# A change to a kernel

A Trainium2 kernel in Tile. Each change is traced through the code before it is run; then its result is given, and at the end why.

## The inputs

From the reference program:

~~~python
D_MODEL = 1024
BATCH = 1
SEQ = 1024
DEPTH = 1
DEC_BATCH = 8
DEC_SEQ = 1
PAST_LEN = 8192
PAGE_SIZE = 128
EXPAND = 2
D_INNER = EXPAND * D_MODEL
HEAD_DIM = 64
N_HEADS = D_INNER // HEAD_DIM
N_GROUPS = 8
HEADS_PER_GROUP = N_HEADS // N_GROUPS
D_STATE = 128
CONV_WIDTH = 4
CONV_DIM = D_INNER + 2 * N_GROUPS * D_STATE
CHUNK = 128
POOL_DIM = D_MODEL
POOL_WINDOWS = (2, 4, 8, 16)
N_POOL_GROUPS = len(POOL_WINDOWS)
POOL_GROUP_DIM = POOL_DIM // N_POOL_GROUPS
POOL_BUF = max(POOL_WINDOWS) - 1
D_FF = -(-8 * D_MODEL // (3 * 256)) * 256
IN_WIDTHS = (D_INNER, CONV_DIM, N_HEADS, POOL_DIM, D_MODEL, D_MODEL)
IN_DIM = sum(IN_WIDTHS)
EPS = 1e-6
kernel_name = 'hybrid_ssd_pool_gated_decoder_step'
_drawn_inputs = setup_inputs
def setup_inputs(seed: int = 0) -> dict:
    key = jax.random.key(seed)
    ks = jax.random.split(key, 24)
    f32 = jnp.float32
    nrm = lambda k, s, sc: jax.random.normal(k, s, f32) * sc
    gain = lambda k, n: 1.0 + nrm(k, (DEPTH, n), 0.05)
    dt0 = jnp.exp(jax.random.uniform(ks[10], (DEPTH, N_HEADS), f32, np.log(1e-3), np.log(1e-1)))
    return {
        'x_prompt': nrm(ks[0], (BATCH, SEQ, D_MODEL), 1.0),
        'x_sample': nrm(ks[1], (DEC_BATCH, DEC_SEQ, D_MODEL), 1.0),
        'state_conv': nrm(ks[2], (DEPTH, DEC_BATCH, CONV_WIDTH - 1, CONV_DIM), 1.0),
        'state_ssm': nrm(ks[3], (DEPTH, DEC_BATCH, N_HEADS, HEAD_DIM, D_STATE), 0.1),
        'state_pool': nrm(ks[4], (DEPTH, DEC_BATCH, POOL_BUF, POOL_DIM), 1.0),
        'norm_mix_pre': gain(ks[5], D_MODEL),
        'norm_mix_post': gain(ks[6], D_MODEL),
        'norm_ffn_pre': gain(ks[7], D_MODEL),
        'norm_ffn_post': gain(ks[8], D_MODEL),
        'w_in': nrm(ks[9], (DEPTH, D_MODEL, IN_DIM), D_MODEL ** -0.5),
        'conv_w': nrm(ks[11], (DEPTH, CONV_WIDTH, CONV_DIM), CONV_WIDTH ** -0.5),
        'conv_b': nrm(ks[12], (DEPTH, CONV_DIM), 0.01),
        'dt_bias': dt0 + jnp.log(-jnp.expm1(-dt0)),
        'a_log': jnp.log(jax.random.uniform(ks[13], (DEPTH, N_HEADS), f32, 1.0, 16.0)),
        'd_skip': 1.0 + nrm(ks[14], (DEPTH, N_HEADS), 0.1),
        'ssm_norm': gain(ks[15], D_INNER),
        'w_pool_group': nrm(ks[16], (DEPTH, N_POOL_GROUPS, POOL_GROUP_DIM, POOL_GROUP_DIM), POOL_GROUP_DIM ** -0.5),
        'pool_scale': 1.0 + nrm(ks[17], (DEPTH, POOL_DIM), 0.1),
        'w_branch_a': nrm(ks[18], (DEPTH, D_INNER, D_MODEL), D_INNER ** -0.5),
        'w_branch_b': nrm(ks[19], (DEPTH, POOL_DIM, D_MODEL), POOL_DIM ** -0.5),
        'w_out': nrm(ks[20], (DEPTH, D_MODEL, D_MODEL), D_MODEL ** -0.5),
        'w_ffn_in': nrm(ks[21], (DEPTH, D_MODEL, 2 * D_FF), D_MODEL ** -0.5),
        'w_ffn_out': nrm(ks[22], (DEPTH, D_FF, D_MODEL), D_FF ** -0.5),
    }
def setup_inputs(seed=0):
    import zlib
    import numpy as np
    out = dict(_drawn_inputs(seed))
    spreads = {}
    factors = {'conv_b': 3.791}
    for name, (base, spread) in spreads.items():
        noise = np.random.default_rng([zlib.crc32(name.encode()), seed]).standard_normal(out[name].shape)
        drawn = base * np.exp(spread * noise) if base else spread * noise
        out[name] = __import__('jax').numpy.asarray(drawn.astype(out[name].dtype))
    for name, factor in factors.items():
        out[name] = (out[name] * factor).astype(out[name].dtype)
    return out
~~~

## The kernel

This version passes the check below. Parts that the changes do not touch are left out, as marked.

~~~python
from contextlib import ExitStack
import concourse.bass as bass
import concourse.tile as tile
from concourse import mybir
from concourse.masks import make_identity
from concourse._compat import with_exitstack
F32 = mybir.dt.float32
F32R = mybir.dt.float32r
AF = mybir.ActivationFunctionType
ALU = mybir.AluOpType
AX = mybir.AxisListType
PSUM = bass.MemoryType.PSUM
DRAM = bass.MemoryType.DRAM
P = 128
SEQ = 1024
NS = 8
T = SEQ + NS
W = T // 3
KT = 8
TH = [slice(i * W, (i + 1) * W) for i in range(3)]
G = 8
R = 4
NCH = 8
EPS = 1e-6
UW = 1060
# ... lines 26 to 29 left out
TOK = (0, 128, 216)
LTH = (slice(0, 384), slice(384, 768), slice(768, T))
# ... lines 32 to 34 left out
Q = T // 4
QS = [slice(i * Q, (i + 1) * Q) for i in range(4)]
TOKQ = (0, 128, 130)
FILL = 4
UNITS = [u for i in range(FILL, NFF) for u in [(i, (0, 1))] + [(i - FILL, (1,))] * (i < 2 * FILL)]
PRODS = (("pj", "B11"), ("Sy", "B21"), ("pj", "T2"), ("T", "T1"), ("Sy", "B22"), ("pj", "T3"), ("pj", "T4"))
# ... lines 41 to 51 left out
PAIRS = ("ga0 u2 z0 u3 ga1 x0 z1 x1 b0 z2 c0 ga2 x2 z3 x3 z4 b1 c1 ga3 x4 z5 x5 gb0 b2 z6 c2 gb1 x6 x7 z7 b3 gb2 c3 gb3").split()
# ... lines 53 to 56 left out
PP_GSSM, PP_PSC, PP_CB, PP_CW, PP_D = 32, 48, 56, 88, 216
NPP = 232
WZ, WX, WB, WC, WU, WGA, WGB = 0, 16, 32, 40, 48, 56, 64
def schedule(main, side, at, extra=(), run=None):
    for n, _ in enumerate(main):
        for i, m in enumerate(extra):
            if m == n:
                run(i)
        for _ in range(at.count(n)):
            next(side, None)
    for _ in side:
        pass
def interleave(main, side, steps):
    for n, _ in enumerate(main):
        for _ in range(int((n + 1) * steps) - int(n * steps) if side is not None else 0):
            if next(side, StopIteration) is StopIteration:
                side = None
                break
    if side is not None:
        for _ in side:
            pass
@with_exitstack
def layer_kernel(ctx: ExitStack, tc: tile.TileContext, xT, wi, wdt, wpool, wbr, wo, wfi,
                 wff, wfo, pp, rows, prevc, prevp, sssm,
                 yT, o_conv, o_ssmp, o_ssms, o_poolp, o_pools):
    nc = tc.nc
    sync, act, dve, pool, pe = nc.sync, nc.scalar, nc.vector, nc.gpsimd, nc.tensor
    const = ctx.enter_context(tc.tile_pool(name="const", bufs=1))
    rp = ctx.enter_context(tc.tile_pool(name="rp", bufs=NR))
    wp = ctx.enter_context(tc.tile_pool(name="wp", bufs=2))
    dram = ctx.enter_context(tc.tile_pool(name="scr", bufs=1, space=DRAM))
    ps_ctx = ExitStack()
    ps = [ps_ctx.enter_context(tc.tile_pool(name="ps", bufs=2, space=PSUM))]
    xp_ctx = ExitStack()
# ... lines 91 to 98 stand in the diff
    def pair_base(name):
        kind = name.rstrip("0123456789")
        return {"ga": WGA, "gb": WGB, "u": WU, "x": WX, "z": WZ, "b": WB, "c": WC}[kind] + 2 * int(name[len(kind):])
    def want(key, src, n=1024, eng=dve, rows_=False, raw=None):
        plan.append((key, src if len(src.shape) == 2 else src.rearrange("p k c -> p (k c)"), n, eng, rows_, raw))
    def plan_weights():
        for blk in range(4):
            want(("in", WU + blk), wi[WU + blk], eng=pool if blk == 1 else dve)
        want(("pool", 0), wpool[0], 512)
        for n, name in enumerate(PAIRS):
            for i in range(2):
# ... lines 110 to 112 left out
        for s in range(3):
            for ob in range(KT):
                want(("br", s, ob), wbr[s, ob], eng=dve if s == 2 else pool)
        for i, (order, kept) in enumerate(WOUT):
# ... lines 117 to 122 left out
        for j, _ in UNITS:
# ... lines 124 to 129 left out
    def w_dma():
        i = stage["nd"]
        if i < len(plan):
            _, src, n, _, _, kind = plan[i]
            if kind == "big":
                raw = big(n, "wu")
            elif kind == "xp":
                raw = xp.tile([P, T], F32, name="wu", tag="x")[:, :n]
            else:
                raw = wp.tile([P, n], F32, name="wr", tag="wr", bufs=2)
            sync.dma_start(out=raw, in_=src)
            stage["raw"].append(raw)
            stage["nd"] += 1
    def w_split():
        i = stage["ns"]
        if i < len(plan) and plan[i][5] is None:
            _, _, n, eng, rows_, _ = plan[i]
            raw = stage["raw"].pop(0)
            if rows_:
                wh, wl = row(n, F32R, "wh"), row(n, F32R, "wl")
            else:
                wh = wp.tile([P, n], F32R, name="wh", tag="wh", bufs=2)
                wl = wp.tile([P, n], F32R, name="wl", tag="wl", bufs=2)
            act.copy(out=wh, in_=raw)
# ... lines 154 to 157 left out
    def load_w(*key):
# ... lines 159 to 164 left out
        return stage["split"].pop(i)
    def load_raw(*key):
# ... lines 167 to 170 left out
        raw = stage["raw"].pop(0)
        w_dma()
        return raw
    x_rows = [xp.tile([P, T], F32, name="xrow", tag="x") if k < 4 else row(name="xrow") for k in range(KT)]
    def load_x(th):
        for k in range(KT):
            sync.dma_start(out=x_rows[k][:, TH[th]], in_=xT[:, k, TH[th]])
# ... lines 178 to 186 left out
    act.dma_start(out=rbc, in_=rows.unsqueeze(0).broadcast_to([P, 64]))
# ... lines 188 to 191 left out
    eps4 = const.tile([P, 1], F32, name="eps4")
    dve.memset(eps4, 4 * EPS)
    ones = const.tile([P, P], F32, name="ones")
    dve.memset(ones, 1.0)
    ident = const.tile([P, P], F32, name="ident")
    make_identity(nc, ident)
    tri = const.tile([P, P], F32, name="tri")
    pool.affine_select(out=tri, in_=ones, pattern=[[1, P]], compare_op=ALU.is_ge, fill=0.0, base=0,
# ... lines 200 to 205 left out
    def pcol(base, i):
        return ppt[:, base + i:base + i + 1]
# ... lines 208 to 211 left out
    def sum_cols(bk, src, toks=TOK, c0=0):
        for i, off in enumerate(toks):
            pe.matmul(bk[:, c0 + i:c0 + i + 1], src[:, off:off + P], ones[:, 0:1], start=True, stop=True)
    def rstd_diag(bk, scale, epst, n=3):
        a = const.tile([P, 6], F32, name="na", tag="na", bufs=2)[:, :n]
        r = const.tile([P, 6], F32, name="nr", tag="nr", bufs=2)[:, :n]
        t = const.tile([P, 6], F32, name="nt", tag="nt", bufs=2)[:, :n]
        act.activation(out=r, in_=bk[:, 0:n], func=AF.Sqrt, scale=scale, bias=epst)
        dve.tensor_scalar(out=a, in0=bk[:, 0:n], scalar1=scale, scalar2=epst, op0=ALU.mult, op1=ALU.add)
        dve.reciprocal(out=r, in_=r)
        dve.tensor_tensor(out=t, in0=r, in1=r, op=ALU.mult)
        dve.scalar_tensor_tensor(out=t, in0=t, scalar=-0.5, in1=a, op0=ALU.mult, op1=ALU.mult)
        dve.scalar_tensor_tensor(out=r, in0=t, scalar=1.5, in1=r, op0=ALU.add, op1=ALU.mult)
        dgs = []
        dr = row(n * P, name="dg")
        for i in range(n):
            dg = dr[:, i * P:(i + 1) * P]
            dve.tensor_scalar(out=dg, in0=ident, scalar1=r[:, i:i + 1], scalar2=None, op0=ALU.mult)
            dgs.append(dg)
        return dgs
    def rstd_spread(dgs, toks=TOK, fence=None):
        ob = bank("T")
        for i, off in enumerate(toks):
            lo = toks[1] + P - off if i == 2 else 0
            mm = pe.matmul(ob[:, off + lo:off + P], ones, dgs[i][:, lo:P], start=True, stop=True)
        if fence is not None:
            fence.append(mm.ins)
        return ob[:, :toks[2] + P]
    def rstd_bank(bk, scale, eps):
        return rstd_spread(rstd_diag(bk, scale, eps))
    xh = [None] * KT
    xl = [None] * KT
    def in_squares(th):
        sacc = row(W, name="sacc0")
        for k in range(KT):
            if k == 0:
                act.activation(out=sacc, in_=x_rows[k][:, TH[th]], func=AF.Square)
            else:
                sq = row(W, name="sq")
                act.activation(out=sq, in_=x_rows[k][:, TH[th]], func=AF.Square)
                (pool if th else dve).tensor_tensor(out=sacc, in0=sacc, in1=sq, op=ALU.add)
        return sacc
    def in_rstd(sacc):
        bk = bank("T")
        sum_cols(bk, sacc)
        return rstd_diag(bk, 1.0 / 1024, eps1)
    def in_scale(th, rB):
        los = []
        sl = TH[th]
        for k in range(KT):
            if th == 0:
                xh[k] = row(dt=F32R, name="xh")
                xl[k] = row(dt=F32R, name="xl")
            with tc.issue_after(los[k - 2]) if k >= 2 else ExitStack():
                dve.scalar_tensor_tensor(out=x_rows[k][:, sl], in0=x_rows[k][:, sl], scalar=pcol(PP_G1, k),
                                         in1=rB, op0=ALU.mult, op1=ALU.mult)
            hi = act.copy(out=xh[k][:, sl], in_=x_rows[k][:, sl])
            lo = dve.tensor_tensor(out=xl[k][:, sl], in0=x_rows[k][:, sl], in1=xh[k][:, sl], op=ALU.subtract)
            los.append(lo.ins)
# ... lines 271 to 273 left out
    def in_units(wts, th, mids=()):
        pts = [bank("pj")[:, :W] for _ in wts]
        for k in range(KT):
            bs = slice(k * P, (k + 1) * P)
            for pt, (wh, wl) in zip(pts, wts):
                last = mm3(pt, wh[:, bs], wl[:, bs], xh[k][:, TH[th]], xl[k][:, TH[th]], k == 0, k == KT - 1)
# ... lines 280 to 283 left out
    def in_unit(wt, th):
        return in_units([wt], th)[0]
    def load_in(blk):
        return load_w("in", blk)
    s_yb = dram.tile([KT, P, T], F32, name="s_yb")
# ... lines 289 to 291 left out
    def pool_proj(gi, first=False):
# ... lines 293 to 299 left out
        def evac(kb, th, pt):
            act.copy(out=us[kb][:, 16 + th * W:16 + (th + 1) * W], in_=pt)
# ... lines 302 to 325 left out
    def pool_group(gi, us):
        w = 2 << gi
        ds = []
        for kb in range(2):
            blk = 2 * gi + kb
            U = us[kb]
# ... lines 332 to 340 left out
            a, st, i = U, 1, 0
# ... lines 342 to 369 left out
    def pool_mix(gi, dh, dl, wts=None):
        wh, wl = wts or load_w("pool", gi)
        for ob in range(2):
            blk = 2 * gi + ob
            yb = row(name="yb")
# ... lines 375 to 381 left out
    dtT = const.tile([P, 9, 32], F32, name="dtT")
    wend = const.tile([P, 8, 32], F32, name="wend")
    acT = const.tile([P, 8, 32], F32, name="acT")
    cd = const.tile([P, 8, 32], F32, name="cd")
    dts = const.tile([P, 2, P], F32, name="dts")
    s_ac = dram.tile([8, 32, P], F32, name="s_ac")
    s_ea = dram.tile([8, 32, P], F32, name="s_ea")
# ... lines 389 to 404 left out
        return act.copy(out=d4[:, TH[th]], in_=pt[:, :W]).ins
    def dt_phase(cp):
        pd = bank("T")
        for c in range(9):
            cs = slice(c * P, (c + 1) * P) if c < 8 else slice(T - P, T)
            pe.matmul(pd[:, c * 32:(c + 1) * 32], d4[:, cs], id4, start=True, stop=True)
        x3 = row(288, name="dx")
        xv = x3.rearrange("p (c h) -> p c h", h=32)
# ... lines 413 to 446 left out
        act.copy(out=acf, in_=b1[:, 0:256])
# ... lines 448 to 475 left out
        for r2 in range(2):
# ... lines 477 to 515 left out
    s_z = dram.tile([16, P, T], F32, name="s_z")
# ... lines 517 to 520 left out
    def prep1(i):
# ... lines 522 to 543 left out
        w = wp.tile([P, 1024], F32R, name=n_, tag=n_, bufs=2)
        act.copy(out=w[:, a_], in_=src)
        dve.tensor_tensor(out=w[:, b_], in0=src, in1=w[:, a_], op=ALU.subtract)
        ring1.append(w)
    def two_(ap):
        return ap.rearrange("p (b c) -> p b c", b=2)
    def pair_rows(name):
        if name[0] in "uxbc":
            o = 16 if name[0] == "u" else 3
            rs = [row(UW, name="U") for _ in range(2)]
            for r_ in rs:
                pool.memset(r_[:, 0:o], 0.0)
        else:
            o = 0
            rs = [row(name="Z" if name[0] == "z" else "gt") for _ in range(2)]
# ... lines 559 to 561 left out
    for n, name in enumerate(PAIRS):
        items1 += [(name, pi) for pi in range(7)]
        if n in MIXES:
            items1.append(("m", MIXES[n]))
    def product1(i):
        name, pi = items1[i]
        if name == "m":
            w = ring1.pop(0)
            gi, hl = pend.pop(0)
# ... lines 571 to 576 left out
        w = ring1.pop(0)
# ... lines 578 to 581 left out
        for b_ in range(2):
            cs = slice(b_ * Q, b_ * Q + Q)
            o = pt[:, b_ * 512:b_ * 512 + Q]
            for k in range(4):
                h, l = operand1(PROD1[pi], k)
                wh_, wl_ = w[:, k * P:(k + 1) * P], w[:, 512 + k * P:512 + (k + 1) * P]
                pe.matmul(o, wh_, h[:, cs], start=first and k == 0, stop=False, skip_group_check=True)
                pe.matmul(o, wh_, l[:, cs], start=False, stop=False, skip_group_check=True)
                pe.matmul(o, wl_, h[:, cs], start=False, stop=k == 3, skip_group_check=True)
        v = pt.rearrange("p (b c) -> p b c", b=2)[:, :, :Q]
        if pi == 0:
            act.copy(out=q22, in_=v)
        elif pi == 1:
            dve.tensor_tensor(out=q12, in0=q22, in1=v, op=ALU.add)
        elif pi == 2:
            act.copy(out=q11, in_=v)
        elif pi == 3:
            dve.tensor_tensor(out=q22, in0=q12, in1=v, op=ALU.add)
        elif pi == 4:
            dve.tensor_tensor(out=q22, in0=q22, in1=v, op=ALU.add)
        elif pi == 5:
# ... lines 603 to 605 left out
    def conv(U, S, cb):
# ... lines 607 to 609 left out
        act.activation(out=S[:, :CW], in_=U[:, 0:CW], func=AF.Identity, scale=tap(0), bias=hcw[:, cb:cb + 1])
        for k in range(1, 4):
            dve.scalar_tensor_tensor(out=S[:, :CW], in0=U[:, k:k + CW], scalar=tap(k), in1=S[:, :CW], op0=ALU.mult, op1=ALU.add)
            if k < 3:
                yield
        act.activation(out=U[:, 0:CW], in_=S[:, :CW], func=AF.Tanh)
        yield
        dve.scalar_tensor_tensor(out=S[:, :CW], in0=U[:, 0:CW], scalar=1.0, in1=S[:, :CW], op0=ALU.add, op1=ALU.mult)
    def spots(U):
        return U[:, SOFF:SOFF + 32].rearrange("p (b k) -> p b k", k=4)
    def finish_pair(name, rs):
        kind = name.rstrip("0123456789")
        n = int(name[len(kind):])
        if kind == "u":
            pend.append((n, pool_split(pool_group(n, rs))))
        elif kind in "xbc":
            if kind == "x":
                src = [(n, 2), (n, 3)]
                cbs, dst = (2 * n, 2 * n + 1), s_x
            else:
                src = [(2 * n, "bc".index(kind)), (2 * n + 1, "bc".index(kind))]
                cbs = tuple((16 if kind == "b" else 24) + 2 * n + j for j in range(2))
                dst = s_b if kind == "b" else s_c
            pv_ = const.tile([P, 2, NS, 3], F32, name="pvx", tag="pvx", bufs=1)
            cs_ = const.tile([P, 2, 27], F32, name="csx", tag="csx", bufs=1)
            nw = const.tile([P, 2, NS], F32, name="nwx", tag="nwx", bufs=1)
            for j in range(2):
                sync.dma_start(out=pv_[:, j], in_=prevc[src[j][0]][:, src[j][1]])
            for j in (1, 0):
                U = rs[j]
                pool.tensor_copy(out=nw[:, j], in_=U[:, 3 + SEQ:3 + T])
                pool.tensor_copy(out=spots(U)[:, :, 0:3], in_=pv_[:, j])
                pool.tensor_copy(out=spots(U)[:, :, 3], in_=nw[:, j])
                pool.tensor_copy(out=cs_[:, j].rearrange("p (b k) -> p b k", k=3),
                                 in_=U[:, SEQ - 1:SEQ + 35].rearrange("p (b k) -> p b k", k=4)[:, :, 1:4])
                S = row(UW, name="S")
                yield from conv(U, S, cbs[j])
                sync.dma_start(out=dst[2 * n + j], in_=S[:, :CW])
                if j:
                    yield
            for j in range(2):
                sync.dma_start(out=o_conv[src[j][0]][:, src[j][1]], in_=cs_[:, j])
            yield
        elif kind == "z":
            for j in (1, 0):
                t = row(name="tz")
                act.activation(out=t, in_=rs[j], func=AF.Tanh, scale=0.5)
                yield
                dve.scalar_tensor_tensor(out=rs[j], in0=t, scalar=1.0, in1=rs[j], op0=ALU.add, op1=ALU.mult)
                sync.dma_start(out=s_z[2 * n + j], in_=rs[j])
                yield
        else:
            for j in (1, 0):
                act.activation(out=rs[j], in_=rs[j], func=AF.Tanh, scale=0.5)
                sync.dma_start(out=(s_ga if kind == "ga" else s_gb)[2 * n + j], in_=rs[j])
                yield
# ... lines 666 to 674 left out
    ps_ctx.close()
    ps_ctx = ExitStack()
    ps[0] = ps_ctx.enter_context(tc.tile_pool(name="ps1", bufs=2, space=PSUM))
    x_rows.clear()
    pend = [(1, pool_split(pool_group(1, us1)))]
# ... lines 680 to 682 left out
    def step_tail():
        while tails and next(tails[0], StopIteration) is StopIteration:
            tails.pop(0)
    s_y = dram.tile([16, P, T], F32, name="s_y")
    s_bc = dram.tile([G, 2, NS * P], F32, name="s_bc")
    SRC = ([s_yb[k] for k in range(8)], [s_y[k] for k in range(8)], [s_y[8 + k] for k in range(8)])
    ops = [[None] * 8 for _ in range(3)]
# ... lines 690 to 693 left out
    def split_op(s, k):
        r_ = raws.pop((s, k))
        h = row(dt=F32R, name="qh")
        l = row(dt=F32R, name="ql")
        if s == 0:
            act.copy(out=h, in_=r_)
            dve.tensor_tensor(out=l, in0=r_, in1=h, op=ALU.subtract)
        else:
            gain = pcol(PP_GSSM, 8 * s - 8 + k)
            act.activation(out=h, in_=r_, func=AF.Copy, scale=gain)
            dve.scalar_tensor_tensor(out=l, in0=r_, scalar=gain, in1=h, op0=ALU.mult, op1=ALU.subtract)
        ops[s][k] = (h, l)
    for i, (name, pi) in enumerate(items1):
# ... lines 707 to 710 left out
        if i == len(items1) - 6:
            t2.clear()
# ... lines 713 to 715 left out
        elif i == len(items1) - 3:
# ... lines 717 to 720 left out
        elif i == len(items1) - 2:
            t43.clear()
            for k in range(4, 7):
                split_op(0, k)
                fetch(0, k + 1)
        if name != "m" and pi == 6:
            tails.append(finish_pair(name, pair["rows"]))
            if name == PAIRS[1]:
                dt_phase2(an)
    while tails:
        step_tail()
    pair.clear()
    xp_ctx.close()
# ... lines 734 to 753 stand in the diff
            grp[g][key] = row(UW, name="S" + key)
            sync.dma_start(out=grp[g][key][:, :CW], in_=src)
    def b4x(ap, n):
# ... lines 757 to 903 stand in the diff
    mh = [None] * 8
    ml = [None] * 8
    s_ma = dram.tile([KT, P, T], F32, name="s_ma")
    s_mb = dram.tile([KT, P, T], F32, name="s_mb")
    def part(rows_, name, q4, k):
        i = q4 * 2 + k // 4
        if rows_[i] is None:
            rows_[i] = row(dt=F32R, name=name)
        return rows_[i][:, k % 4 * Q:k % 4 * Q + Q]
    def branch(s):
        for ob in range(KT):
            wh, wl = load_w("br", s, ob)
            if s == 2:
                gt, ma, mb = (big(name=n_) for n_ in ("gl", "ma", "mb"))
                for r_, d_ in ((gt, s_ga), (ma, s_ma), (mb, s_mb)):
                    sync.dma_start(out=r_, in_=d_[ob])
                sls = QS
            else:
                gt = row(name="gl")
                if s == 0:
# ... lines 924 to 933 stand in the diff
                    pts[i] = bank("pj")[:, :sl.stop - sl.start]
                bs = slice(k * P, (k + 1) * P)
                h, l = ops[s][k]
                mm3(pts[i], wh[:, bs], wl[:, bs], h[:, sl], l[:, sl], k == 0, k == 7)
            def evac(i):
                sl, pt = sls[i], pts[i]
                g_ = gt[:, sl]
                if s == 0:
                    dve.scalar_tensor_tensor(out=g_, in0=g_, scalar=1.0, in1=pt, op0=ALU.add, op1=ALU.mult)
                elif s == 1:
                    act.copy(out=g_, in_=pt)
                else:
                    m_ = ma[:, sl]
                    dve.tensor_tensor(out=m_, in0=m_, in1=pt, op=ALU.add)
                    dve.scalar_tensor_tensor(out=g_, in0=g_, scalar=1.0, in1=rBs[:, sl], op0=ALU.add, op1=ALU.mult)
                    dve.tensor_tensor(out=m_, in0=m_, in1=g_, op=ALU.mult)
                    pool.tensor_tensor(out=m_, in0=m_, in1=mb[:, sl], op=ALU.add)
# ... lines 951 to 958 stand in the diff
                    if ob == KT - 1:
                        ops[s][k] = None
                        if k == 0:
                            fetch(s + 1, 0)
# ... lines 963 to 969 stand in the diff
                yield
            else:
# ... lines 972 to 992 stand in the diff
    xr = {}
    keep = {}
    H2 = 2 * Q
    def chunk(c):
        return slice(c * H2, (c + 1) * H2)
    def load_xr(c):
        xr[c] = []
        for i in range(4):
            r_ = row(name="xr")
            sync.dma_start(out=r_.rearrange("p (o t) -> p o t", o=2), in_=xT[:, 2 * i:2 * i + 2, chunk(c)])
            xr[c].append(r_)
    def sq_add(src, sl, first, eng=pool):
        if first:
            act.activation(out=sacc[:, sl], in_=src, func=AF.Square)
        else:
            q = big(sl.stop - sl.start, "sq")
            act.activation(out=q, in_=src, func=AF.Square)
            eng.tensor_tensor(out=sacc[:, sl], in0=sacc[:, sl], in1=q, op=ALU.add)
    def sum_diag(c):
        bk = bank("T")
        for p in range(2):
            sum_cols(bk, sacc[:, QS[2 * c + p]], TOKQ, 3 * p)
        return rstd_diag(bk, 1.0 / 1024, eps1, 6)
    def spread(dgs):
        return [rstd_spread(dgs[3 * p:3 * p + 3], TOKQ) for p in range(2)]
    def wout_pass(c):
        order, kept = WOUT[c]
        for i, ob in enumerate(order):
            wh, wl = keep.pop(ob) if ob in keep else load_w("wo", c, ob)
# ... lines 1022 to 1025 left out
            dst = mo[c][ob // 2][:, ob % 2 * H2:ob % 2 * H2 + H2]
            for p in range(2):
                pt = bank("pj")[:, :Q]
                for k in range(KT):
                    bs = slice(k * P, (k + 1) * P)
                    mm3(pt, wh[:, bs], wl[:, bs], part(mh, "", 2 * c + p, k), part(ml, "", 2 * c + p, k),
                        k == 0, k == KT - 1)
                act.copy(out=dst[:, QS[p]], in_=pt)
                sq_add(dst[:, QS[p]], QS[2 * c + p], i == 0, dve if i == KT - 1 or WSQ[2 * c + p] else pool)
                yield
    B = [{}, {}]
    def operand(c, name, k):
        if name in ("B11", "B12"):
            rs, o = B[c][name], k
        elif name in ("B22", "B21"):
            rs, o = B[c]["B2"][k // 2], k % 2 * 2 + (name == "B22")
        else:
            rs, o = B[c]["T"][k // 2 * 2 + (name in ("T2", "T4"))], k % 2 + 2 * (name in ("T3", "T4"))
        return tuple(r_[:, o * Q:(o + 1) * Q] for r_ in rs)
    def pair(name):
        return row(dt=F32R, name=name + "h"), row(dt=F32R, name=name + "l")
    def post_norm(c):
        dgs = sum_diag(c)
        yield
        rb = spread(dgs)
        for i in range(4):
            r_ = mo[c][i]
            for o in range(2):
                for p in range(2):
                    ap = r_[:, (2 * o + p) * Q:(2 * o + p + 1) * Q]
                    dve.scalar_tensor_tensor(out=ap, in0=ap, scalar=pcol(PP_GPOST, 2 * i + o), in1=rb[p],
# ... lines 1057 to 1062 left out
            yield
        del xr[c]
        dgs = sum_diag(c)
        yield
        rb = spread(dgs)
        B[c].update(B11=pair("b11"), B2=[pair("b2") for _ in range(2)], T=[pair("bt") for _ in range(4)])
        if c == 0:
            B[c]["B12"] = pair("b12")
# ... lines 1071 to 1074 left out
        def split(h, l, src, eng=dve):
            act.copy(out=h, in_=src)
            eng.tensor_tensor(out=l, in0=src, in1=h, op=ALU.subtract)
        def norm(i):
            for o in range(2):
                for p in range(2):
                    ap = mo[c][i][:, (2 * o + p) * Q:(2 * o + p + 1) * Q]
                    dve.scalar_tensor_tensor(out=ap, in0=ap, scalar=pcol(PP_GFFN, 2 * i + o), in1=rb[p],
                                             op0=ALU.mult, op1=ALU.mult)
        for i in range(2):
            norm(i)
            for name, p in (("B11", 0), ("B12", 1)):
                if name in B[c]:
                    split(two(B[c][name][0], i), two(B[c][name][1], i), halves(i, p))
        yield
        for i in range(2):
            norm(2 + i)
            split(*B[c]["B2"][i], mo[c][2 + i])
        yield
        ts = {}
        for n, (i, j) in enumerate(((0, 0), (0, 1), (1, 0), (1, 1)) if c == 0 else ((0, 0), (1, 0), (0, 1), (1, 1))):
            if j == 0:
                ts[i] = (big(name="tt"), big(name="tt"))
            ta, tb = (two(r_, j) for r_ in ts[i])
            if j == 0:
                dve.tensor_tensor(out=ta, in0=halves(i, 1), in1=halves(i, 0), op=ALU.subtract)
                dve.tensor_tensor(out=tb, in0=halves(2 + i, 1), in1=ta, op=ALU.subtract)
            else:
                dve.tensor_tensor(out=ta, in0=halves(2 + i, 1), in1=halves(i, 1), op=ALU.subtract)
                dve.tensor_tensor(out=tb, in0=halves(2 + i, 0), in1=two(ts[i][1], 0), op=ALU.subtract)
            for n_ in (1, 0):
                h, l = B[c]["T"][2 * i + n_]
                split(two(h, j), two(l, j), (ta, tb)[n_], pool if n_ in TPOOL[c][j] else dve)
            if n % 2 or c == 0:
                yield
        mo[c] = None
    s_act = dram.tile([NFF, P, T], F32, name="s_act")
    def fill_units():
        for j in range(FILL):
# ... lines 1114 to 1116 left out
            for i, (wh, wl) in enumerate(wgt):
                for p in range(2):
                    pt = bank("pj")[:, :Q]
                    for k in range(KT):
                        bs = slice(k * P, (k + 1) * P)
                        h, l = operand(0, f"B{k // 4 + 1}{p + 1}", k % 4)
                        mm3(pt, wh[:, bs], wl[:, bs], h, l, k == 0, k == KT - 1)
# ... lines 1124 to 1127 left out
                    yield
            sync.dma_start(out=s_act[j][:, chunk(0)], in_=wk[:, 0:H2])
        del B[0]["B12"]
    ring = []
    sums = {}
    def prep(u, pi):
# ... lines 1134 to 1137 left out
        lo_, hi_ = slice(0, 512), slice(512, 1024)
        if pi == 0:
            src = g_[:, lo_]
        elif pi == 1:
            src = g_[:, hi_]
        elif pi == 2:
# ... lines 1144 to 1146 left out
        elif pi == 3:
            src = s_[:, lo_]
        elif pi == 4:
            src = s_[:, hi_]
            dve.tensor_tensor(out=src, in0=g_[:, hi_], in1=src, op=ALU.subtract)
        elif pi == 5:
            src = s_[:, lo_]
            dve.tensor_tensor(out=src, in0=g_[:, lo_], in1=u_[:, lo_], op=ALU.subtract)
        else:
            src = u_[:, hi_]
            del sums[u]
        t = (u * 7 + pi) % 3
        if t == 2:
            w = row(1024, F32R, "wx")
        else:
            n_ = ("wh", "wl")[t]
            w = wp.tile([P, 1024], F32R, name=n_, tag=n_, bufs=2)
        act.copy(out=w[:, lo_], in_=src)
        dve.tensor_tensor(out=w[:, hi_], in0=src, in1=w[:, lo_], op=ALU.subtract)
        ring.append(w)
    slots = [(u, pi) for u in range(len(UNITS)) for pi in range(7)]
    work = {}
    def product(i):
        u, pi = slots[i]
        j, cs = UNITS[u]
        tag, bname = PRODS[pi]
        w = ring.pop(0)
        for c in cs:
# ... lines 1175 to 1177 left out
            pt = bank("Sy"[c] if tag == "Sy" else tag)[:, :Q]
# ... lines 1179 to 1210 left out
        act.copy(out=h, in_=raw)
# ... lines 1212 to 1248 left out
    def finish(sl, toks):
# ... lines 1250 to 1255 left out
        bk = bank("T")
# ... lines 1257 to 1261 left out
        for ob in range(KT):
# ... lines 1263 to 1285 left out
        for _ in ffn_out(s):
# ... lines 1287 to 1290 left out
    side = None
    for sl, toks in zip(LTH, ((0, 128, 256), (0, 128, 256), LTOK)):
        interleave(ffn_out(s, (sl,), True), side, 1)
        side = finish(sl, toks)
    for _ in side:
# ... lines 1296 to 1363 left out
~~~

## The check

Each version is built for the chip and then run in the instruction-level simulator with its race detector on. The run must end, and the outputs must be finite and agree with the reference within bounds. A version can fail by a data race, a semaphore race, a deadlock, NaN or inf, wrong values, a read of memory that it has not written, or a refusal by the build. The simulator fills memory that was never written with NaN and refuses most reads of bytes that still belong to an earlier tile. Tile gives a tile its slot at its first write; tiles of one tag take their slots in the order in which the code first writes them, while other ready work may be reordered; a deadlock over slots is found when the kernel is built. The race detector takes semaphore waits and drains, with what follows from them, as order. Queue order serves between TensorE's matmuls and transposes, except in the row-tile case below; on another engine it does not order a compute instruction's write after an earlier compute instruction's read, whatever the distance. It also counts as data races, when nothing orders them, two engines on one PSUM bank and 32-partition quadrant, reads included; two matmuls from different row tiles of one tiling mode into one bank and quadrant; and two Pool instructions in which different Q7 cores both read or both write the same 16 partitions, the cores being counted from each operand's start partition. A wait on an engine's compute instruction covers its earlier compute instructions. Most reads of SBUF or PSUM bytes last written under another tensor's name are refused, padding included.

## Change 1, to the kernel above

~~~diff
--- before.py
+++ after.py
@@ -91,8 +91,9 @@
     xp = xp_ctx.enter_context(tc.tile_pool(name="xp", bufs=4))
     def row(n=T, dt=F32, name="row"):
         return rp.tile([P, n], dt, name=name, tag="R")
+    BANKS = [{"pj": 4, "T": 2, "S": 1, "y": 1}]
     def bank(tag):
-        return ps[0].tile([P, 512], F32, name=tag, tag=tag, bufs={"pj": 4, "T": 2, "S": 1, "y": 1}[tag])
+        return ps[0].tile([P, 512], F32, name=tag, tag=tag, bufs=BANKS[0][tag])
     def dbank():
         return ps[0].tile([P, 1024], F32, name="dj", tag="dj", bufs=3)
     plan = []
@@ -734,20 +735,21 @@
     ps_ctx.close()
     ps_ctx = ctx.enter_context(ExitStack())
     ps[0] = ps_ctx.enter_context(tc.tile_pool(name="ps2", bufs=2, space=PSUM))
+    BANKS[0] = {"pj": 3, "T": 2, "S": 2, "y": 1}
     xh[:], xl[:] = [None] * KT, [None] * KT
     split_op(0, 7)
     ssd_ctx = ExitStack()
     sp = ssd_ctx.enter_context(tc.tile_pool(name="sp", bufs=2))
     ssacc = const.tile([P, T], F32, name="ssacc")
     rBs = ssacc
-    srd = [None]
+    srd = [None] * 3
     def ssm_rms(th, step):
         if step == 0:
             bk = bank("T")
             sum_cols(bk, ssacc[:, TH[th]])
-            srd[0] = rstd_diag(bk, 1.0 / 2048, eps4)
+            srd[th] = rstd_diag(bk, 1.0 / 2048, eps4)
         else:
-            act.copy(out=ssacc[:, TH[th]], in_=rstd_spread(srd[0]))
+            act.copy(out=ssacc[:, TH[th]], in_=rstd_spread(srd[th]))
     grp = [dict() for _ in range(G)]
     def load_group(g):
         for key, src in (("B", s_b[g]), ("C", s_c[g]), ("x0", s_x[2 * g]), ("x1", s_x[2 * g + 1])):
@@ -757,147 +759,187 @@
         return ap.unsqueeze(2).broadcast_to([P, ap.shape[1], n])
     def samples(S):
         return S[:, SOFF:SOFF + 32].rearrange("p (b k) -> p b k", k=4)[:, :, 0]
-    def ssd(g):
+    def v3(t):
+        return t.rearrange("p (b n) -> p b n", n=P)
+    def group_start(g):
         d = grp[g]
-        SB, SC, SX = d["B"], d["C"], (d["x0"], d["x1"])
         tb = bank("T")
         bcs = sp.tile([P, 2, NS], F32, name="bcs", tag="bcs", bufs=1)
-        for i, S in enumerate((SB, SC)):
-            pool.tensor_copy(out=bcs[:, i], in_=samples(S))
+        for i, k in enumerate("BC"):
+            pool.tensor_copy(out=bcs[:, i], in_=samples(d[k]))
         pe.transpose(tb[:16, 0:P], bcs.rearrange("p a b -> p (a b)"), ident)
         bcr = sp.tile([16, P], F32, name="bcr", tag="bcr", bufs=1)
         act.copy(out=bcr, in_=tb[:16, 0:P])
         sync.dma_start(out=s_bc[g].rearrange("a (b n) -> (a b) n", n=P), in_=bcr)
-        Y = [row(name="Y") for _ in range(2)]
+        d["h"] = None
+    pairs = [(g, q) for g in range(G) for q in range(NCH // 2)]
+    cur = {}
+    def decay(n):
+        g, q = pairs[n]
         hs = slice(4 * g, 4 * g + 4)
-        pend = [None, None]
-        hst = [None]
-        eA = [None]
-        def stage1(c):
-            cs = slice(c * P, (c + 1) * P)
-            tb = bank("T")
-            pe.transpose(tb[:, 0:P], SB[:, cs], ident)
-            pe.transpose(tb[:, P:2 * P], SX[0][:, cs], ident)
-            pe.transpose(tb[:, 2 * P:3 * P], SX[1][:, cs], ident)
-            pe.matmul(tb[:, 3 * P:], SB[:, cs], SC[:, cs], start=True, stop=True)
-            BT = sp.tile([P, P], F32, name="BT", tag="BT")
-            act.copy(out=BT, in_=tb[:, 0:P])
-            xv = tb[:, P:3 * P].rearrange("p (r q) -> p r q", r=R)
-            xdt = sp.tile([P, R, 64], F32, name="xdt", tag="xdt")
-            dve.tensor_tensor(out=xdt, in0=xv, in1=b4x(dtT[:, c, hs], 64), op=ALU.mult)
-            wx = sp.tile([P, R, 64], F32, name="wx", tag="wx")
-            dve.tensor_tensor(out=wx, in0=xv, in1=b4x(wend[:, c, hs], 64), op=ALU.mult)
-            CB = sp.tile([P, P], F32, name="CB", tag="CB")
-            dve.tensor_tensor(out=CB, in0=tb[:, 3 * P:], in1=tri, op=ALU.mult)
-            E = sp.tile([P, R, P], F32, name="E", tag="E", bufs=3)
-            sync.dma_start(out=E, in_=s_ac[c, hs].unsqueeze(0).broadcast_to([P, R, P]))
+        E = row(1024, name="E").rearrange("p (c r i) -> p c r i", c=2, r=R)
+        for j in range(2):
+            sync.dma_start(out=E[:, j], in_=s_ac[2 * q + j, hs].unsqueeze(0).broadcast_to([P, R, P]))
+        for j in range(2):
             for h in range(R):
-                act.activation(out=E[:, h], in_=E[:, h], func=AF.Relu, scale=-1.0,
-                               bias=acT[:, c, 4 * g + h:4 * g + h + 1])
-            act.activation(out=E, in_=E, func=AF.Exp, scale=-1.0)
-            dve.tensor_tensor(out=E, in0=E, in1=CB.unsqueeze(1).broadcast_to([P, R, P]), op=ALU.mult)
-            if c % 2 == 0:
-                eA[0] = sp.tile([P, 2, 2, P], F32, name="eA", tag="eA")
-                for r2 in range(2):
-                    for c2 in range(2):
-                        sync.dma_start(out=eA[0][r2 * 64:(r2 + 1) * 64, :, c2],
-                                       in_=s_ea[c + c2, hs].rearrange("(a r) i -> r a i", r=2)[r2].unsqueeze(0)
-                                       .broadcast_to([64, 2, P]))
-            return BT, xdt, wx, eA[0], E
-        def stage2(c, BT, xdt, wx, eA, E):
-            hT = hst[0]
-            if c % 2 == 0:
-                pend[1] = bank("y")
-            yb = pend[1]
+                act.activation(out=E[:, j, h], in_=E[:, j, h], func=AF.Relu, scale=-1.0,
+                               bias=acT[:, 2 * q + j, 4 * g + h:4 * g + h + 1])
+            act.activation(out=E[:, j], in_=E[:, j], func=AF.Exp, scale=-1.0)
+        eA = sp.tile([P, 2, 2, P], F32, name="eA", tag="eA", bufs=3)
+        for r2 in range(2):
+            for c2 in range(2):
+                sync.dma_start(out=eA[r2 * 64:(r2 + 1) * 64, :, c2],
+                               in_=s_ea[2 * q + c2, hs].rearrange("(a r) i -> r a i", r=2)[r2].unsqueeze(0)
+                               .broadcast_to([64, 2, P]))
+        cur[n] = {"E": E, "eA": eA}
+    def stage1(n, j):
+        g, q = pairs[n]
+        d, u = grp[g], cur[n]
+        c = 2 * q + j
+        hs = slice(4 * g, 4 * g + 4)
+        cs = slice(c * P, (c + 1) * P)
+        tb = bank("T")
+        pe.transpose(tb[:, 0:P], d["B"][:, cs], ident)
+        pe.transpose(tb[:, P:2 * P], d["x0"][:, cs], ident)
+        pe.transpose(tb[:, 2 * P:3 * P], d["x1"][:, cs], ident)
+        pe.matmul(tb[:, 3 * P:], d["B"][:, cs], d["C"][:, cs], start=True, stop=True)
+        BT = sp.tile([P, P], F32, name="BT", tag="BT", bufs=3)
+        act.copy(out=BT, in_=tb[:, 0:P])
+        xv = tb[:, P:3 * P].rearrange("p (r q) -> p r q", r=R)
+        wx = sp.tile([P, R, 64], F32, name="wx", tag="wx", bufs=3)
+        dve.tensor_tensor(out=wx, in0=xv, in1=b4x(wend[:, c, hs], 64), op=ALU.mult)
+        xdt = sp.tile([P, R, 64], F32, name="xdt", tag="xdt", bufs=4)
+        dve.tensor_tensor(out=xdt, in0=xv, in1=b4x(dtT[:, c, hs], 64), op=ALU.mult)
+        CB = sp.tile([P, P], F32, name="CB", tag="CB", bufs=2)
+        dve.tensor_tensor(out=CB, in0=tb[:, 3 * P:], in1=tri, op=ALU.mult)
+        E = u["E"][:, j]
+        dve.tensor_tensor(out=E, in0=E, in1=CB.unsqueeze(1).broadcast_to([P, R, P]), op=ALU.mult)
+        u[j] = BT, wx, xdt
+    def stage2(n, j):
+        g, q = pairs[n]
+        d, u = grp[g], cur[n]
+        c = 2 * q + j
+        hs = slice(4 * g, 4 * g + 4)
+        BT, wx, xdt = u[j]
+        hT, eA = d["h"], u["eA"]
+        sb = bank("S")
+        pe.matmul(sb[:, :256], BT, wx.rearrange("p r q -> p (r q)"), start=True, stop=True)
+        for a in range(2 if c else 0):
+            pe.matmul(sb[:, (2 + a) * P:(3 + a) * P], hT[:, 2 * a:2 * a + 2, :].rearrange("p r q -> p (r q)"),
+                      d["C"][:, c * P:(c + 1) * P], start=True, stop=True)
+        if j == 1:
+            yb = bank("y")
             yv = yb.rearrange("p (a c i) -> p a c i", a=2, c=2)
-            sb = bank("S")
-            pe.matmul(sb[:, :256], BT, wx.rearrange("p r q -> p (r q)"), start=True, stop=True)
-            for a in range(2 if c else 0):
-                pe.matmul(sb[:, (2 + a) * P:(3 + a) * P], hT[:, 2 * a:2 * a + 2, :].rearrange("p r q -> p (r q)"),
-                          SC[:, c * P:(c + 1) * P], start=True, stop=True)
-            for h in range(R):
-                o = yv[(h % 2) * 64:(h % 2) * 64 + 64, h // 2, c % 2, :]
-                pe.matmul(o, xdt[:, h, :], E[:, h, :], start=True, stop=True)
-            sv = sb[:, :256].rearrange("p (r q) -> p r q", r=R)
-            hn = sp.tile([P, R, 64], F32, name="hT", tag="hT")
-            if c == 0:
-                act.copy(out=hn, in_=sv)
-            else:
-                pool.tensor_tensor(out=hn, in0=hT, in1=b4x(cd[:, c, hs], 64), op=ALU.mult)
-                dve.tensor_tensor(out=hn, in0=hn, in1=sv, op=ALU.add)
-            hst[0] = hn
-            if c:
-                dve.tensor_tensor(out=eA[:, :, c % 2], in0=eA[:, :, c % 2],
-                                  in1=sb[:, 2 * P:].rearrange("p (a i) -> p a i", a=2), op=ALU.mult)
-            if c % 2 == 1:
-                for a in range(2):
-                    s2 = slice((c - 1) * P, (c + 1) * P)
-                    dve.scalar_tensor_tensor(out=Y[a][:, s2], in0=SX[a][:, s2], scalar=pcol(PP_D, 2 * g + a),
-                                             in1=yb[:, a * 256:(a + 1) * 256], op0=ALU.mult, op1=ALU.add)
-                    c2 = 1 if c == 1 else 0
-                    s2 = slice((c - 1 + c2) * P, (c + 1) * P)
-                    pool.tensor_tensor(out=Y[a][:, s2], in0=Y[a][:, s2],
-                                       in1=eA[:, a, c2:].rearrange("p c i -> p (c i)"), op=ALU.add)
-        bc = []
-        dst = {}
-        def v3(t):
-            return t.rearrange("p (b n) -> p b n", n=P)
-        def decode(a, step):
-            hp = 2 * g + a
-            if step == 0:
-                if a == 0:
-                    for i in range(2):
-                        bc.append(row(1024, name="bc"))
-                        sync.dma_start(out=bc[i], in_=s_bc[g, i].unsqueeze(0).broadcast_to([P, 1024]))
-                st = row(1024, name="st")
-                sync.dma_start(out=v3(st), in_=sssm[hp])
-                dx = sp.tile([P, NS], F32, name="dx", tag="dx", bufs=1)
-                dve.tensor_tensor(out=dx, in0=samples(SX[a]), in1=dts[:, 0, hp * 8:hp * 8 + 8], op=ALU.mult)
-                tmp = row(1024, name="tmp") if a == 0 else bc[0]
-                pool.tensor_tensor(out=v3(tmp), in0=v3(bc[0]), in1=b4x(dx, P), op=ALU.mult)
-                dve.tensor_tensor(out=v3(st), in0=v3(st), in1=b4x(dts[:, 1, hp * 8:hp * 8 + 8], P), op=ALU.mult)
-                dst[a] = (st, tmp)
-            elif step == 1:
-                st, tmp = dst[a]
-                dve.tensor_tensor(out=st, in0=st, in1=tmp, op=ALU.add)
-                sync.dma_start(out=o_ssms[hp], in_=v3(st))
-                pool.tensor_tensor(out=tmp, in0=st, in1=bc[1], op=ALU.mult)
-            else:
-                st, tmp = dst.pop(a)
-                ys = sp.tile([P, NS], F32, name="ys", tag="ys", bufs=1)
-                dve.reduce_sum(out=ys, in_=v3(tmp), axis=AX.X)
-                dve.scalar_tensor_tensor(out=Y[a][:, SEQ:T], in0=samples(SX[a]), scalar=pcol(PP_D, hp), in1=ys,
-                                         op0=ALU.mult, op1=ALU.add)
-        st1 = {}
-        for u in range(2 * NCH + 2):
-            if u % 2 == 0 and u < 2 * NCH:
-                st1[u // 2] = stage1(u // 2)
-            if u >= 3 and u % 2 == 1:
-                c = (u - 3) // 2
-                stage2(c, *st1.pop(c))
-            if u in (4, 6, 8, 10, 12, 14):
-                decode(int(u >= 10), (u - 4) // 2 % 3)
-            if u == 14 and g + 1 < G:
-                load_group(g + 1)
-            if u == 15:
-                for a in range(2):
-                    d[f"z{a}"] = row(name="Z")
-                    sync.dma_start(out=d[f"z{a}"], in_=s_z[2 * g + a])
-            if u < 2 * NCH + 1:
-                yield
-        sync.dma_start(out=o_ssmp[g], in_=hst[0].rearrange("p r q -> p (r q)"))
+            for i in range(2):
+                for h in range(R):
+                    o = yv[(h % 2) * 64:(h % 2) * 64 + 64, h // 2, i, :]
+                    pe.matmul(o, u[i][2][:, h, :], u["E"][:, i, h], start=True, stop=True)
+        sv = sb[:, :256].rearrange("p (r q) -> p r q", r=R)
+        hn = sp.tile([P, R, 64], F32, name="hT", tag="hT")
+        if c == 0:
+            act.copy(out=hn, in_=sv)
+        else:
+            pool.tensor_tensor(out=hn, in0=hT, in1=b4x(cd[:, c, hs], 64), op=ALU.mult)
+            dve.tensor_tensor(out=hn, in0=hn, in1=sv, op=ALU.add)
+            dve.tensor_tensor(out=eA[:, :, j], in0=eA[:, :, j],
+                              in1=sb[:, 2 * P:].rearrange("p (a i) -> p a i", a=2), op=ALU.mult)
+        d["h"] = hn
+        if j == 1:
+            if q == 0:
+                d["Y"] = [row(name="Y") for _ in range(2)]
+            Y = d["Y"]
+            for a in range(2):
+                s2 = slice((c - 1) * P, (c + 1) * P)
+                dve.scalar_tensor_tensor(out=Y[a][:, s2], in0=d[f"x{a}"][:, s2], scalar=pcol(PP_D, 2 * g + a),
+                                         in1=yb[:, a * 256:(a + 1) * 256], op0=ALU.mult, op1=ALU.add)
+                c2 = 1 if c == 1 else 0
+                s2 = slice((c - 1 + c2) * P, (c + 1) * P)
+                pool.tensor_tensor(out=Y[a][:, s2], in0=Y[a][:, s2],
+                                   in1=eA[:, a, c2:].rearrange("p c i -> p (c i)"), op=ALU.add)
+            del cur[n]
+    def decode(g, a, step):
+        d = grp[g]
+        hp = 2 * g + a
+        X = samples(d[f"x{a}"])
+        if step == 0:
+            if a == 0:
+                d["bc"] = []
+                for i in range(2):
+                    d["bc"].append(row(1024, name="bc"))
+                    sync.dma_start(out=d["bc"][i], in_=s_bc[g, i].unsqueeze(0).broadcast_to([P, 1024]))
+            bc = d["bc"]
+            st = row(1024, name="st")
+            sync.dma_start(out=v3(st), in_=sssm[hp])
+            dx = sp.tile([P, NS], F32, name="dx", tag="dx", bufs=1)
+            dve.tensor_tensor(out=dx, in0=X, in1=dts[:, 0, hp * 8:hp * 8 + 8], op=ALU.mult)
+            tmp = row(1024, name="tmp") if a == 0 else bc[0]
+            pool.tensor_tensor(out=v3(tmp), in0=v3(bc[0]), in1=b4x(dx, P), op=ALU.mult)
+            dve.tensor_tensor(out=v3(st), in0=v3(st), in1=b4x(dts[:, 1, hp * 8:hp * 8 + 8], P), op=ALU.mult)
+            d["st"] = st, tmp
+        elif step == 1:
+            st, tmp = d["st"]
+            dve.tensor_tensor(out=st, in0=st, in1=tmp, op=ALU.add)
+            sync.dma_start(out=o_ssms[hp], in_=v3(st))
+            pool.tensor_tensor(out=tmp, in0=st, in1=d["bc"][1], op=ALU.mult)
+        else:
+            st, tmp = d.pop("st")
+            ys = sp.tile([P, NS], F32, name="ys", tag="ys", bufs=1)
+            dve.reduce_sum(out=ys, in_=v3(tmp), axis=AX.X)
+            dve.scalar_tensor_tensor(out=d["Y"][a][:, SEQ:T], in0=X, scalar=pcol(PP_D, hp), in1=ys,
+                                     op0=ALU.mult, op1=ALU.add)
+            if a == 1:
+                del d["bc"]
+    def load_z(g):
+        d = grp[g]
+        sync.dma_start(out=o_ssmp[g], in_=d["h"].rearrange("p r q -> p (r q)"))
+        d["Z"] = [row(name="Z") for _ in range(2)]
+        for a in range(2):
+            sync.dma_start(out=d["Z"][a], in_=s_z[2 * g + a])
+        for k in ("B", "C", "x0", "x1", "h"):
+            del d[k]
+    def group_end(g):
+        Y, Z = grp[g]["Y"], grp[g]["Z"]
         for a in range(2):
             blk = 2 * g + a
-            dve.tensor_tensor(out=Y[a], in0=Y[a], in1=d[f"z{a}"], op=ALU.mult)
+            dve.tensor_tensor(out=Y[a], in0=Y[a], in1=Z[a], op=ALU.mult)
             sync.dma_start(out=s_y[blk], in_=Y[a])
             if blk == 0:
                 act.activation(out=ssacc, in_=Y[a], func=AF.Square)
             else:
-                q = row(name="q")
-                act.activation(out=q, in_=Y[a], func=AF.Square)
-                pool.tensor_tensor(out=ssacc, in0=ssacc, in1=q, op=ALU.add)
-        d.clear()
-        yield
+                act.activation(out=Z[a], in_=Y[a], func=AF.Square)
+                pool.tensor_tensor(out=ssacc, in0=ssacc, in1=Z[a], op=ALU.add)
+        grp[g].clear()
+    def ssd_all():
+        N = len(pairs)
+        decay(0)
+        for n in range(N + 2):
+            g, q = pairs[min(n, N - 1)]
+            if n < N and q == 0:
+                group_start(g)
+            if n + 1 < N:
+                decay(n + 1)
+            if n < N:
+                stage1(n, 0)
+            yield
+            if 1 <= n <= N:
+                stage2(n - 1, 0)
+            if n < N and q >= 1:
+                decode(g, (2 * q - 2) // 3, (2 * q - 2) % 3)
+            if n >= 2 and pairs[n - 2][1] == 3:
+                group_end(pairs[n - 2][0])
+            yield
+            if n < N:
+                stage1(n, 1)
+            if n < N and q == 2 and g + 1 < G:
+                load_group(g + 1)
+            yield
+            if 1 <= n <= N:
+                stage2(n - 1, 1)
+                if pairs[n - 1][1] == 3:
+                    load_z(pairs[n - 1][0])
+            if n < N and q >= 1:
+                decode(g, (2 * q - 1) // 3, (2 * q - 1) % 3)
+            yield
     lp = []
     def big(n=T, name="big", dt=F32):
         return lp[0].tile([P, n], dt, name=name, tag="big")
@@ -924,10 +966,6 @@
                     sync.dma_start(out=gt, in_=s_gb[ob])
                 sls = TH
             pts = [None] * len(sls)
-            if s == 2 and ob == 0:
-                for th in range(3):
-                    ssm_rms(th, 0)
-                    ssm_rms(th, 1)
             def mms(i, k):
                 sl = sls[i]
                 if k == 0:
@@ -951,8 +989,7 @@
                     hi, lo = part(mh, "mh", i, ob), part(ml, "ml", i, ob)
                     act.activation(out=hi, in_=m_, func=AF.Copy, scale=0.5)
                     dve.scalar_tensor_tensor(out=lo, in0=m_, scalar=0.5, in1=hi, op0=ALU.mult, op1=ALU.subtract)
-            edge = ob == 0 or ob == KT - 1
-            if edge and s < 2 or ob == 0:
+            if s < 2 and ob in (0, KT - 1):
                 for k in range(8):
                     for i in range(len(sls)):
                         mms(i, k)
@@ -963,7 +1000,7 @@
                         if k < 7:
                             fetch(s + 1, k + 1)
                         split_op(s + 1, k)
-                    if k in (2, 5):
+                    if k in (1, 2, 4, 5, 7):
                         yield
                 for i in range(len(sls)):
                     evac(i)
@@ -972,21 +1009,41 @@
                 for i in range(len(sls)):
                     for k in range(8):
                         mms(i, k)
+                        if k == 3:
+                            yield
+                    if s == 2 and ob == 0 and i < 3:
+                        ssm_rms(i, 0)
+                    if s == 2 and ob == 0:
+                        if i == 2:
+                            for th in range(3):
+                                ssm_rms(th, 1)
+                            for i_ in range(3):
+                                evac(i_)
+                        elif i == 3:
+                            evac(3)
+                        yield
+                        continue
                     evac(i)
                     yield
             if s < 2:
                 sync.dma_start(out=(s_mb, s_ma)[s][ob], in_=gt)
-    def chain(g0, g1):
-        for g in range(g0, g1):
-            yield from ssd(g)
     load_group(0)
-    interleave(branch(0), chain(0, 4), 3.4)
-    interleave(branch(1), chain(4, 8), 3.4)
+    side = ssd_all()
+    for s, steps in ((0, 1.62), (1, 1.45)):
+        for n, _ in enumerate(branch(s)):
+            for _ in range(int((n + 1) * steps) - int(n * steps)):
+                next(side, None)
+        for _ in side if s else ():
+            pass
     ssd_ctx.close()
     lp.append(ctx.enter_context(tc.tile_pool(name="lp", bufs=4)))
     for _ in branch(2):
         pass
     ops.clear()
+    ps_ctx.close()
+    ps_ctx = ctx.enter_context(ExitStack())
+    ps[0] = ps_ctx.enter_context(tc.tile_pool(name="ps3", bufs=2, space=PSUM))
+    BANKS[0] = {"pj": 4, "T": 2, "S": 1, "y": 1}
     s_h = dram.tile([KT, P, T], F32, name="s_h")
     sacc = ssacc
     mo = [[None] * 4, [None] * 4]
~~~

### Trace

1. Hunks in order.
- `BANKS` replaces the literal bank counts in `bank`. It is the same dict until it is rebound.
- After pool `ps2` opens, the counts become pj 3, T 2, S 2, y 1. `srd` becomes a list of three.
- `ssd(g)` is replaced by `group_start`, `decay`, `stage1`, `stage2`, `decode`, `load_z`, `group_end` and one generator `ssd_all`. This touches tags BT, wx, xdt, CB, eA, hT, the R rows, and banks T, S and y.
- In `branch`, the rms moves from the head of s == 2 into ob 0. That block leaves the k-outer path, and the yields change.
- The driver runs one `side` over branches 0 and 1 with steps 1.62 and 1.45.
- After branch(2), `ps2` closes and `ps3` opens with pj 4, T 2, S 1, y 1.

2. PSUM space. `ps2` holds 3+2+2+1 = 8 banks of 2 KiB, and `ps3` holds 4+2+1+1 = 8. `BANKS[0]` is rebound right after `ps2` opens, so every `ps2` tile sees the new counts. The close comes after `for _ in branch(2): pass`, and `ssm_rms` copies its spread bank into `ssacc`, so no printed later line uses a `ps2` tile. Closed.

3. Do three pj banks suffice? For s < 2 the edge blocks hold `pts[0..2]`, three banks, and then evacuate. Inner blocks evacuate after each i. For s == 2, ob 0, i = 0, 1, 2 fill three banks without evacuation. At i == 2 the line `for i_ in range(3): evac(i_)` precedes the request for a fourth bank at i = 3. Later blocks hold one at a time. The count closes.

4. The rms. Step 0 for th 0, 1, 2 reads `ssacc[:, TH[th]]`, 344 columns each, before any step 1 overwrites it. Each result is in its own `srd[th]`. The tags na, nr and nt have 2 buffers, but `r` is consumed inside `rstd_diag`, and only the `dg` row survives. Step 1 writes all of `ssacc` before `evac(0)` reads `rBs[:, sl]`, even though QS (258 wide) straddles TH. Three `dg` rows plus 16 rows of `ops[2]` come before the first eight mh/ml rows. Closed by the order of the i == 2 block.

5. First trips of `ssd_all`.
- decay(0) runs. Then n=0: group_start(0), decay(1), stage1(0,0), yield, yield, stage1(0,1), yield, yield.
- n=1: decay(2), stage1(1,0); stage2(0,0), decode(0,0,0); stage1(1,1); stage2(0,1), decode(0,0,1).
- n=2: decode(0,0,2) and decode(0,1,0), with load_group(1) in between.
- n=3: decode(0,1,1) and (0,1,2).
- n=4: stage2(3,·), load_z(0). n=5: group_end(0).

`d["Y"]` is made in stage2(0,1) at n=1. The first sample write to it is at n=2. Columns 0:1024 and SEQ:T are both written before the multiply by Z. The group 0 keys deleted in `load_z` have no later reader.

6. Tag counts with stage1 running a pair ahead.
- BT and wx: at stage1(n,0) the live ones are (n-1,0), (n-1,1) and (n,0), three of 3. stage2(n-1,0) drops one before stage1(n,1).
- xdt is read only at j == 1. At stage1(n,1) the live ones are two of n-1 and two of n, four of 4.
- eA: decay(n+1) holds n-1, n and n+1, three of 3.
- hT: old and new, two of 2. `load_z` reads the final one before the next group's c == 0 allocation.
- CB is consumed in the same call.

No cycle arises in these tags.

7. Space in sp. Old: E took 6144, eA 4096, BT 1024, xdt and wx 2048 each. New: no E, eA 6144, BT 1536, wx 3072, xdt 4096. The sum falls by 512 bytes. Closed.

8. R slots, the tighter question. E is now a row of tag R. In iteration q == 3, decay(n+1) finds E for n-1, n and n+1 (3), the current B, C, x0, x1 (4), Y (2), bc0, bc1 and st (3), and the next group (4): 16 rows. At q == 1, decode's first step finds 3 E, 4 group rows, the old Y and Z (4), and its own 4: 15. The old peak was about 12, at the Z load.

Branch adds 16 operand rows plus `gl`, so 33 in total. At ob 7 of branch 0 the branch peak is about 19. The side there has done 71 to 74 steps and holds 11 to 13 rows, so about 32. `NR` is on a left-out line. The printed later phase gives a lower bound: `post_norm(1)` holds B[0] without B12 (14), B[1] (14) and `mo[1]` (4), 32 rows, and 34 if B12 still lives. The margin is unseen but plausible. It remains a risk, not a finding.

9. Is `s_y` written before it is fetched? Each block of branches 0 and 1 yields 6 times: edge 5+1, inner 3×2. Each of these two branches yields 48 times. group_end(g) lies in the second segment of n = 4g+5, so it is done after 16g+22 side steps: 70 for g=3, 134 for g=7.
- Branch 0, ob 7 starts after 42 yields: int(68.04) = 68 steps. fetch(1,k+1) at k=5 needs block 6, group 3. Yields at k = 1, 2 and 4 have passed by then: int(45·1.62) = 72, at least 70. fetch(1,5) at k=4 needs group 2, 54 steps.
- Branch 1 starts with int(77.76) = 77 done. Its ob 7 starts after 77 + int(60.9) = 137 steps. The generator has 34·4 = 136 yields, so all sixteen blocks are written before fetch(2,0).

The suspicion of a read of unwritten DRAM closes on these counts.

10. Last trips. n=32: `min(n, N-1)` guards the index, stage2(31,·) and load_z(7) run. n=33: `pairs[31][1] == 3` gives group_end(7). group_end(6) is at n=29. decay stops at 31, decode at n=31 with (7,1,2). Complete.

11. Arithmetic. `E[:, j]` carries chunk 2q+j from `s_ac`, with bias `acT[:, 2 * q + j, ...]`. stage1 multiplies it by CB of the same c. The y matmuls take `u[i][2]` with `u["E"][:, i, h]` into `yv[..., i, :]`, matching old `c % 2`. At c == 0 the upper half of the S bank is neither written nor read. `c2 = 1 if c == 1` keeps chunk 0 from adding eA. `group_end` squares Y into Z after the multiply has read Z, and `ssacc` sums sixteen blocks as before.

12. Banks and engines. Every y and S matmul is its own `start=True, stop=True` group into disjoint columns or quadrants. The Trainium skill's PSUM page says such a start clears bits, not data, so the neighbours survive. Contraction is always 128 partitions, so no second row tile appears. ScalarE's and VectorE's reads of the T bank are separated by Tile's bank tracking. Pool operands are all in SBUF and all start at partition 0. A second S bank only relaxes waits.

13. DRAM and names. `s_bc[g]` is written in group_start at n=4g and read in decode at n=4g+1. `v3`, `pairs` and `cur` are defined before use. `for _ in side if s else ()` parses as a conditional iterable, so branch 0 does not drain the side.

14. Weighing. No certain fault was found. The riskiest new reads are the fetches of `s_y` blocks 6 and 7 in branch 0, closed by 72 steps against 70. The remaining doubt is slot pressure of tag R, 33 rows against an unseen `NR`, which would show as a deadlock at build. The forecast is a pass.

Verdict before the run: it passes the check (chance of passing: 77 in 100).

### Result

The version passed the check. It also gave the right result on a Trainium2 chip.

## Why change 1 passed

A near version produced NaN or inf:

~~~text
NonfiniteError: s_y_1017 has 132096 nan elements, 100%
~~~

From that version to this one:

~~~diff
--- before.py
+++ after.py
@@ -736,5 +736,5 @@
     ps_ctx = ctx.enter_context(ExitStack())
     ps[0] = ps_ctx.enter_context(tc.tile_pool(name="ps2", bufs=2, space=PSUM))
-    BANKS[0] = {"pj": 3, "T": 2, "S": 1, "y": 2}
+    BANKS[0] = {"pj": 3, "T": 2, "S": 2, "y": 1}
     xh[:], xl[:] = [None] * KT, [None] * KT
     split_op(0, 7)
@@ -743,12 +743,12 @@
     ssacc = const.tile([P, T], F32, name="ssacc")
     rBs = ssacc
-    srd = [None]
+    srd = [None] * 3
     def ssm_rms(th, step):
         if step == 0:
             bk = bank("T")
             sum_cols(bk, ssacc[:, TH[th]])
-            srd[0] = rstd_diag(bk, 1.0 / 2048, eps4)
+            srd[th] = rstd_diag(bk, 1.0 / 2048, eps4)
         else:
-            act.copy(out=ssacc[:, TH[th]], in_=rstd_spread(srd[0]))
+            act.copy(out=ssacc[:, TH[th]], in_=rstd_spread(srd[th]))
     grp = [dict() for _ in range(G)]
     def load_group(g):
@@ -786,5 +786,5 @@
                                bias=acT[:, 2 * q + j, 4 * g + h:4 * g + h + 1])
             act.activation(out=E[:, j], in_=E[:, j], func=AF.Exp, scale=-1.0)
-        eA = sp.tile([P, 2, 2, P], F32, name="eA", tag="eA", bufs=2)
+        eA = sp.tile([P, 2, 2, P], F32, name="eA", tag="eA", bufs=3)
         for r2 in range(2):
             for c2 in range(2):
@@ -1030,5 +1030,5 @@
     load_group(0)
     side = ssd_all()
-    for s, steps in ((0, 1.46), (1, 1.4)):
+    for s, steps in ((0, 1.62), (1, 1.45)):
         for n, _ in enumerate(branch(s)):
             for _ in range(int((n + 1) * steps) - int(n * steps)):
~~~

The easiest place to break is the hand-off of `s_y` through DRAM. `group_end(g)` writes blocks 2g and 2g+1 in the second segment of n = 4g+5, which is side step 16g+22. `fetch(s + 1, k + 1)` in the last block of a branch reads them, and only the step rate places the write earlier in the code. That rule comes from the code: a read traced before its write has nothing to wait for.

Branches 0 and 1 each yield 48 times, and k = 5 of the last block of branch 0 comes after 45 yields. `fetch(1, 6)` then needs group 3, step 70. The passing rate 1.62 gives int(72.9) = 72. The near rate 1.46 gives int(65.7) = 65, so block 6 is read unwritten. The message fits: `s_y_1017` has 132096 NaN elements, exactly 128 × 1032, one whole block. It does not name the block; block 6 is the likely one, as the first to fall short.

By count, the near version falls short again in branch 1. It has done at most 70 + 63 = 133 steps before block 14, which needs 134 (no run shows this second case). The passing version enters the last block of branch 1 with 77 + 60 = 137, past all 136 yields.

The trace in hindsight. The forecast was right. Step 9 decided it: 72 steps against 70, and 137 against 134, both recounted and correct. It named this as the riskiest access, and the near run confirms it.

Step 8 has two false ranges. "The side there has done 71 to 74 steps" should start at 68: ob 7 begins after 42 yields, int(68.04) = 68, as step 9 itself says, and k = 7 comes after 46 yields, 74 steps. "Holds 11 to 13 rows" is too low at the top: side step 70, run after the yield at k = 2, is the second segment of n = 17, a q == 1 iteration. There `decode(4, 0, 0)` comes before `group_end(3)`, which is the case that step 8 itself counts as 15 rows. With its branch peak of about 19 that makes up to about 34, not 32.

Step 8 also rested on `NR`, on a left-out line, and called the margin "plausible". The pass settles that the R slots suffice with no deadlock; it does not show how much room is left.

To carry over. When a producer generator is paced against a consumer by a step rate, count the producer's steps at every read of its DRAM output, at the tightest k as well as at block starts, and compare with the step that writes it.
